# A change to a kernel

A Trainium2 kernel in Tile for eight cores. Each change is traced through the code before it is run; then its result is given, and at the end why.

## The inputs

From the reference program:

~~~python
D_MODEL = 2048
BATCH = 1
SEQ = 256
DEPTH = 2
PLE_DIM = 256
D_FF = 4 * D_MODEL
EPS = 1e-6
SB_HEADS = 8
SB_HEAD_DIM = D_MODEL // (2 * SB_HEADS)
SB_BLOCK = 128
SB_W = SB_HEADS * SB_HEAD_DIM
GLA_HEADS = 8
GLA_DV = D_MODEL // (2 * GLA_HEADS)
GLA_DK = GLA_DV // 2
GLA_GATE_RANK = 16
GLA_TAU = 16.0
GLA_CHUNK = 64
GLA_K = GLA_HEADS * GLA_DK
GLA_V = GLA_HEADS * GLA_DV
AB_SPLITS = [SB_W, 2 * SB_W, 3 * SB_W, 3 * SB_W + GLA_K, 3 * SB_W + 2 * GLA_K,
             3 * SB_W + 2 * GLA_K + GLA_V, 3 * SB_W + 2 * GLA_K + GLA_V + GLA_GATE_RANK]
AB_IN = 3 * SB_W + 2 * GLA_K + 2 * GLA_V + GLA_GATE_RANK
AB_OUT = SB_W + GLA_V
SSD_INNER = 2 * D_MODEL
SSD_HEAD_DIM = 64
SSD_HEADS = SSD_INNER // SSD_HEAD_DIM
SSD_GROUPS = 8
SSD_STATE = 128
SSD_CONV = 4
SSD_CHUNK = 128
SSD_BC = SSD_GROUPS * SSD_STATE
SSD_CONV_DIM = SSD_INNER + 2 * SSD_BC
SSD_IN = SSD_INNER + SSD_CONV_DIM + SSD_HEADS
kernel_name = "hybrid_stickbreak_gla_ssd_block"
F32 = jnp.float32
~~~

The reference program's inputs, by name, type and shape, before any split over the cores:

~~~text
x: bfloat16 [1, 256, 2048]
p: bfloat16 [2, 1, 256, 256]
norm_mix: bfloat16 [2, 2048]
norm_mlp: bfloat16 [2, 2048]
ab_w_in: bfloat16 [1, 2048, 6160]
ab_w_gate_up: bfloat16 [1, 16, 512]
ab_b_gate: bfloat16 [1, 512]
ab_gla_norm: bfloat16 [1, 128]
ab_w_out: bfloat16 [1, 2048, 2048]
ssd_w_in: bfloat16 [1, 2048, 10304]
ssd_conv_w: bfloat16 [1, 4, 6144]
ssd_conv_b: bfloat16 [1, 6144]
ssd_dt_bias: bfloat16 [1, 64]
ssd_a_log: bfloat16 [1, 64]
ssd_d: bfloat16 [1, 64]
ssd_norm: bfloat16 [1, 4096]
ssd_w_out: bfloat16 [1, 4096, 2048]
mlp_w_up: bfloat16 [2, 2048, 8192]
mlp_w_down: bfloat16 [2, 8192, 2048]
ple_w_proj: bfloat16 [2, 256, 2048]
ple_w_gate: bfloat16 [2, 2048, 2048]
final_norm: bfloat16 [2048]
~~~

## The kernel

This version passes the check below. Parts that the changes do not touch are left out, as marked.

~~~python
from contextlib import ExitStack
import concourse.bass as bass
from concourse import mybir
BF = mybir.dt.bfloat16
F32 = mybir.dt.float32
AF = mybir.ActivationFunctionType
OP = mybir.AluOpType
AX = mybir.AxisListType
C8 = ("core_a", "core_b", "hbm")
GROUPS = [list(range(8))]
D = 2048
EPS = 1e-6
# ... lines 13 to 29 left out
def kernel(tc, ins, outs):
    nc = tc.nc
    V, S, P, T = nc.vector, nc.scalar, nc.gpsimd, nc.tensor
    out = outs[0]
    es = ExitStack()
    with es:
        cp = es.enter_context(tc.tile_pool(name="const", bufs=1))
# ... lines 37 to 39 left out
        a1 = ph1.enter_context(tc.tile_pool(name="ph1", bufs=2))
        pp = es.enter_context(tc.tile_pool(name="psum", bufs=8, space=bass.MemoryType.PSUM))
        def psum(shape, dt=F32):
            return pp.tile(shape, dt, name="ps", tag="ps")
        def bc(ap_, shape):
            return ap_.to_broadcast(shape)
        def rcv_tile(w=256):
            big_ = ap.tile([128, 8 * 258], BF, name="rcv", tag="rcv", bufs=4)
# ... lines 48 to 54 stand in the diff
                                  mybir.DependencyInfo(mybir.DependencyClass.Sync, mybir.DependencyReason.DATA),
                                  reason="pace weight loads")
            chain.append(i)
            return i
        def rowsrc(a):
            return a.rearrange("(k p) c -> p k c", p=128)
        def sdma(out_ap, in_ap):
            nc.sync.dma_start(out=out_ap, in_=in_ap)
        def load_blk(shape, tag, src, kstep, cstep, bufs=None, name=None):
            w = wp.tile(shape, BF, name=name or tag, tag=tag, bufs=bufs)
            for c in range(0, shape[2], cstep):
# ... lines 66 to 87 stand in the diff
        sdma(wgu[16:17, :], ins["ab_b_gate"][:, :])
        wdma(win[:, :, GQ:GQ + 64], wsrc[:, :, bass.ds(pid * 64 + 3072, 64)], 3)
        wdma(win[:, :, SQ:SQ + 128], wsrc[:, :, bass.ds(pid * 128, 128)], 3)
        xo = []
        for t in range(2):
            xo_t = a1.tile([128, 256], BF, name="xo_t")
            sdma(xo_t[:], ins["x"][0, t * 128:(t + 1) * 128, bass.ds(pid * 256, 256)])
            xo.append(xo_t)
        wdma(win[:, :, SK:SK + 128], wsrc[:, :, bass.ds(pid * 128 + 1024, 128)], 3)
        prm = cp.tile([64, 128], BF, name="prm")
        V.memset(prm[:], 0.0)
        sdma(prm[16:20, :], ins["norm_mlp"].rearrange("l (j p) -> (l j) p", p=128))
        sdma(prm[20:22, :], ins["norm_mix"][1, bass.ds(pid * 256, 256)].rearrange("(j p) -> j p", p=128))
        wdma(win[:, :, GO:GO + 128], wsrc[:, :, bass.ds(pid * 128 + 5136, 128)], 3)
        sdma(prm[23:27, :], ins["ssd_norm"][0].rearrange("(j p) -> j p", p=128))
        cw = ins["ssd_conv_w"][0]
        for k in range(2):
            sdma(prm[27 + k * 6:31 + k * 6, :], cw[k, bass.ds(pid * 512, 512)].rearrange("(j p) -> j p", p=128))
        wdma(win[:, :, SV:SV + 128], wsrc[:, :, bass.ds(pid * 128 + 2048, 128)], 3)
        for k in range(2, 4):
            sdma(prm[27 + k * 6:31 + k * 6, :], cw[k, bass.ds(pid * 512, 512)].rearrange("(j p) -> j p", p=128))
        for i in range(2):
# ... lines 110 to 121 stand in the diff
        sdma(wproj[:], ins["ple_w_proj"].rearrange("l (k p) c -> p l k c", p=128))
# ... lines 123 to 137 stand in the diff
        identf = cp.tile([128, 128], F32, name="identf")
        P.memset(identf[:], 0.0)
        aff(identf[:], [[-1, 128]], OP.not_equal, 1.0, 0, 1)
        identb = cp.tile([128, 128], BF, name="identb")
        V.tensor_copy(identb[:], identf[:])
        onesf = cp.tile([128, 128], F32, name="onesf")
        V.memset(onesf[:], 1.0)
        onesb = cp.tile([128, 128], BF, name="onesb")
        V.memset(onesb[:], 1.0)
        neghalf = cp.tile([128, 1], F32, name="neghalf")
        V.memset(neghalf[:], -0.5)
# ... lines 149 to 160 left out
        V.tensor_scalar(out=big[:], in0=ge_rc[:], scalar1=1e30, scalar2=None, op0=OP.mult)
        nbig = cp.tile([128, 128], BF, name="nbig")
        V.tensor_scalar(out=nbig[:], in0=ge_rc[:], scalar1=-1e30, scalar2=None, op0=OP.mult)
        lebd = cp.tile([128, 128], F32, name="lebd")
# ... lines 165 to 169 left out
        cumT = cp.tile([128, 128], F32, name="cumT")
        V.tensor_scalar(out=cumT[:], in0=lebd[:], scalar1=-1.0 / 16, scalar2=None, op0=OP.mult)
        sfxT = cp.tile([128, 128], F32, name="sfxT")
        V.tensor_scalar(out=sfxT[:], in0=gtbd[:], scalar1=-1.0 / 16, scalar2=None, op0=OP.mult)
        le8 = cp.tile([128, 128], F32, name="le8")
        V.tensor_scalar(out=le8[:], in0=le_rc[:], scalar1=0.125, scalar2=None, op0=OP.mult)
        sgn = cp.tile([128, 1], F32, name="sgn")
        V.memset(sgn[0:64, :], 1.0)
        V.memset(sgn[64:128, :], -1.0)
# ... lines 179 to 222 stand in the diff
                cc.wait_inc(cc.sems[0], inc, acquire=[dst[:]])
        def a2a(t, dst, src):
            with tc.collective(replica_groups=GROUPS, shared_outs=[dst[:]], sems=1, stream=f"m{t}") as cc:
                inc = cc.remote_dma_broadcast_einops(dst[:], src[:], remote_sem=cc.sems[0], rearrange="R p S f -> S p R f")
                cc.wait_inc(cc.sems[0], inc, acquire=[dst[:]])
        def gather_stat(t, src):
            dst = ap.tile([128, 8, 1], F32, name="statg", bufs=4)
            with tc.collective(replica_groups=GROUPS, shared_outs=[dst[:]], sems=1, stream=f"s{t}") as cc:
                inc = cc.remote_dma_broadcast_einops(dst[:], src[:], remote_sem=cc.sems[0], repeat="R p f -> S p R f")
                cc.wait_inc(cc.sems[0], inc, acquire=[dst[:]])
            return dst
        def tok_stat(src):
            sq = ap.tile([128, 2, 128], BF, name="sqh", bufs=1)
            S.activation(sq[:], src[:], AF.Square)
            ps = psum([128, 1])
            for j in range(2):
                T.matmul(ps[:], lhsT=sq[:, j, :], rhs=onesb[:, 0:1], start=(j == 0), stop=(j == 1))
            st = ap.tile([128, 1], F32, name="st", bufs=4)
            V.tensor_copy(st[:], ps[:])
            return st
# ... lines 243 to 249 left out
        def spread(r):
            dg = ap.tile([128, 128], F32, name="dg", bufs=1)
            V.tensor_scalar(out=dg[:], in0=identf[:], scalar1=r[:], scalar2=None, op0=OP.mult)
            ps = psum([128, 128])
            T.matmul(ps[:], lhsT=onesf[:], rhs=dg[:], start=True, stop=True)
            rb = ap.tile([128, 128], F32, name="rb", bufs=4)
            S.copy(rb[:], ps[:])
            return rb
        def proj_fm(c0, m, tk, ps_ap):
            for k in range(16):
                T.matmul(ps_ap, lhsT=win[:, k, c0:c0 + m], rhs=xT[:, k, tk], start=(k == 0), stop=(k == 15))
        def proj_tm(c0, n, t, ps_ap):
            for k in range(16):
                T.matmul(ps_ap, lhsT=xT[:, k, t * 128:(t + 1) * 128], rhs=win[:, k, c0:c0 + n],
# ... lines 264 to 354 stand in the diff
            T.matmul(zp[:, i, :], lhsT=skT[:, tks[b]], rhs=sqT[:, tks[q]], start=True, stop=(b != q))
            if b == q:
                T.matmul(zp[:, i, :], lhsT=identb[:], rhs=nbig[:], start=False, stop=True)
        sp = a1.tile([128, 3, 128], F32, name="s_sp", bufs=1)
        V.tensor_scalar(out=sp[:], in0=zp[:], scalar1=40.0, scalar2=None, op0=OP.min)
# ... lines 360 to 365 stand in the diff
            if b == q:
                T.matmul(cps[:, i, :], lhsT=identb[:], rhs=big[:], start=False, stop=False)
# ... lines 368 to 398 stand in the diff
                T.matmul(ops[:, t, :], lhsT=sv[QK[i][1]][:], rhs=w_[:, i, :], start=(i == bl[0]), stop=(i == bl[-1]))
            V.tensor_copy(pays[t][:, 0:128], ops[:, t, :])
            og_ = rcv_tile()
            gather(t, og_, pays[t])
            hg.append(og_)
        prmT = cp.tile([128, 64], F32, name="prmT")
        pps = psum([128, 64], BF)
        T.transpose(pps[:], prm[:], identb[0:64, 0:64])
        V.tensor_copy(prmT[:], pps[:])
        for t in range(2):
            ps = psum([128, 2, 128], BF)
            for j in range(2):
# ... lines 411 to 416 stand in the diff
            for t in range(2):
                for k in range(2):
                    T.transpose(ps[:, k, tks[t]], ptok[:, l, t, k * 128:(k + 1) * 128], identb[:])
            pT = a1.tile([128, 2, 256], BF, name="pT")
            S.copy(pT[:], ps[:])
            pTs.append(pT)
        hpp = cp.tile([128, 2, 256], F32, name="hpp")
        ps2 = psum([128, 2, 256])
        for j in range(2):
            for k in range(2):
                T.matmul(ps2[:, j, :], lhsT=wproj[:, 0, k, j * 128:(j + 1) * 128], rhs=pTs[0][:, k, :],
                         start=(k == 0), stop=(k == 1))
        S.activation(hpp[:], ps2[:], AF.Copy, scale=0.5)
        hppt = cp.tile([128, 2, 256], F32, name="hppt")
        ps2 = psum([128, 2, 256])
        for t in range(2):
# ... lines 433 to 489 stand in the diff
                ps = psum([128, 4, 128])
                for m in range(4):
                    mm_ = b * 4 + m
                    for k in range(16):
# ... lines 494 to 502 stand in the diff
                payr[t] = ap.tile([128, 8, 256], BF, name="payr", tag="payr", bufs=2)
            pay = payr[t]
            for b in banks:
                ps = psum([128, 4, 128])
                for m in range(4):
                    mm_ = b * 4 + m
                    for k in range(8):
                        T.matmul(ps[:, m, :], lhsT=dn[l][:, k, mm_ * 128:(mm_ + 1) * 128], rhs=act[t][:, k, :],
                                 start=(k == 0), stop=(k == 7))
                V.tensor_tensor(out=pay[:, 2 * b:2 * b + 2, :].rearrange("p s (j f) -> p (s j) f", j=2), in0=ps[:],
                                in1=bc(r2[t][:].unsqueeze(1), [128, 4, 128]), op=OP.mult)
            if banks[-1] == 3:
                rc = rcv_tile()
                a2a(t, rc, pay)
                rcv[t] = rc
        def mlp_sum(l, t):
# ... lines 519 to 521 left out
            pay = ap.tile([128, 256], BF, name="pay", tag="pay", bufs=4)
            hv = h[t][:].rearrange("p j f -> p (j f)")
            V.tensor_tensor(out=pay[:], in0=ps[:], in1=hv, op=OP.add)
            rc = rcv_tile()
# ... lines 526 to 539 left out
        def ple_gate(t):
            ps = psum([128, 2, 128])
            for m in range(2):
                for k in range(16):
                    T.matmul(ps[:, m, :], lhsT=wg[0][:, k, m * 128:(m + 1) * 128],
                             rhs=rcv[t][:, k // 2, (k % 2) * 128:(k % 2 + 1) * 128], start=(k == 0), stop=(k == 15))
            th = ap.tile([128, 2, 128], F32, name="th", bufs=1)
            S.activation(th[:], ps[:], AF.Tanh, scale=0.5)
            V.tensor_tensor(out=th[:], in0=th[:], in1=hpp[:, :, tks[t]], op=OP.mult)
# ... lines 549 to 555 stand in the diff
        a_neg = cp.tile([128, 8], F32, name="a_neg")
        S.activation(a_neg[:], rowf[:, 8:16], AF.Exp)
        V.tensor_scalar(out=a_neg[:], in0=a_neg[:], scalar1=-1.0, scalar2=None, op0=OP.mult)
        dhalf = cp.tile([128, 8], F32, name="dhalf")
# ... lines 560 to 575 stand in the diff
        pss_ = [None]
        def fm(t, c0, ps_ap):
            for k in range(16):
                T.matmul(ps_ap, lhsT=ssi[:, k, c0:c0 + 128],
                         rhs=rcv[t][:, k // 2, (k % 2) * 128:(k % 2 + 1) * 128], start=(k == 0), stop=(k == 15))
        def tm(t, rhs, ps_ap):
            for k in range(16):
                T.matmul(ps_ap, lhsT=rcv[t][:, k // 2, (k % 2) * 128:(k % 2 + 1) * 128],
# ... lines 584 to 601 left out
        def in_dt(t):
# ... lines 603 to 622 left out
            da = a2.tile([128, 8], F32, name="d_da", bufs=2)
# ... lines 624 to 645 left out
        def conv(t):
            xc = xcs[t]
            xs2 = a2.tile([128, 6, 128], BF, name="xs2", bufs=2)
            for i0, n in ((4, 2), (0, 4)):
                ps = psum([128, 4, 128])
                for i in range(n):
                    for k in range(4):
                        T.matmul(ps[:, i, :], lhsT=diag[:, k * 6 + i0 + i, :], rhs=xc[:, i0 + i, k:k + 128],
                                 start=(k == 0), stop=False)
                    T.matmul(ps[:, i, :], lhsT=diag[:, 24 + i0 + i, :], rhs=onesb[:], start=False, stop=True)
                tn = a2.tile([128, 4, 128], F32, name="c_tn", tag="f2k", bufs=2)
                S.activation(tn[:, 0:n, :], ps[:, 0:n, :], AF.Tanh, scale=0.5)
# ... lines 658 to 665 stand in the diff
                V.tensor_tensor(out=dm[:], in0=bc(gt_rc[:].unsqueeze(1), [128, 4, 128]),
                                in1=bc(da[:, b * 4:b * 4 + 4].unsqueeze(2), [128, 4, 128]), op=OP.mult)
                ps = psum([128, 4, 128])
# ... lines 669 to 674 stand in the diff
            dec = a2.tile([128, 8], F32, name="dec", bufs=1)
            S.activation(dec[:], psm[:, 128:136], AF.Exp)
            cbm = a2.tile([128, 128], BF, name="cbm", bufs=1)
            V.tensor_tensor(out=cbm[:], in0=psm[:, 0:128], in1=le8[:], op=OP.mult)
            pst = psum([128, 4, 128], BF)
            for i in range(4):
                T.transpose(pst[:, i, :], xs2[:, i, :], identb[:])
            xtk = a2.tile([128, 8, 64], BF, name="xtk", bufs=1)
            S.copy(xtk[:].rearrange("p h e -> p (h e)"), pst[:].rearrange("p i f -> p (i f)"))
            V.tensor_tensor(out=ee[:], in0=ee[:], in1=bc(cbm[:].unsqueeze(1), [128, 8, 128]), op=OP.mult)
# ... lines 685 to 707 left out
            sy = ap.tile([128, 1], F32, name="st", bufs=4)
# ... lines 709 to 723 left out
        def ssd_out(t):
            yT = yTs[t]
            pay = ap.tile([128, 8, 256], BF, name="payr", tag="payr", bufs=2)
            for b in range(4):
                ps = psum([128, 4, 128])
                for m in range(4):
                    mm_ = b * 4 + m
                    for k in range(4):
                        T.matmul(ps[:, m, :], lhsT=wso[k // 2][:, k % 2, mm_ * 128:(mm_ + 1) * 128], rhs=yT[:, k, :],
                                 start=(k == 0), stop=(k == 3))
                dst = pay[:, 2 * b:2 * b + 2, :].rearrange("p s (j f) -> p (s j) f", j=2)
                if b % 2 == 0:
                    S.copy(dst, ps[:])
                else:
                    V.tensor_copy(dst, ps[:])
            rc = rcv_tile()
            a2a(t, rc, pay)
            rcv[t] = rc
        def ssd_sum(t):
            rb = spread(rstd_tok(stg[t], 4096, -0.5))
            ps = psum([128, 2, 128])
            for r in range(8):
                T.matmul(ps[:].rearrange("p j f -> p (j f)"), lhsT=identb[:], rhs=rcv[t][:, r, :], start=(r == 0), stop=(r == 7))
            hn = ap.tile([128, 2, 128], F32, name="h", tag="h", bufs=4)
# ... lines 748 to 778 stand in the diff
                T.matmul(ps[:], lhsT=rcv[t][:, k // 2, (k % 2) * 128:(k % 2 + 1) * 128], rhs=wg[1][:, k, :],
                         start=(k == 0), stop=(k == 15))
            th = ap.tile([128, 256], F32, name="th", bufs=1)
            S.activation(th[:], ps[:], AF.Tanh, scale=0.5)
            V.tensor_tensor(out=th[:], in0=th[:], in1=hppt[:, t, :], op=OP.mult)
            hn = ap.tile([128, 256], F32, name="hn", tag="h", bufs=4)
            V.tensor_tensor(out=hn[:], in0=th[:], in1=hq[t][:], op=OP.add)
            pay = ap.tile([128, 129], F32, name="payf", bufs=2)
            jy = ap.tile([128, 256], BF, name="pay", tag="pay", bufs=4)
            S.activation(jy[:], hn[:], AF.Square, accum_out=pay[:, 128:129])
            V.tensor_tensor(out=pay[:, 0:128].bitcast(BF), in0=hn[:], in1=gfin[:], op=OP.mult)
            rc = ap.tile([128, 8, 129], F32, name="rcf", tag="rcv", bufs=4)
# ... lines 791 to 805 left out
~~~

## The check

Each version is built for the chip and then run in the instruction-level simulator with its race detector on. The run must end, and the outputs must be finite and agree with the reference within bounds. A version can fail by a data race, a semaphore race, a deadlock, NaN or inf, wrong values, a read of memory that it has not written, or a refusal by the build. The simulator fills memory that was never written with NaN and refuses most reads of bytes that still belong to an earlier tile. Tile gives a tile its slot at its first write; tiles of one tag take their slots in the order in which the code first writes them, while other ready work may be reordered; a deadlock over slots is found when the kernel is built.

## Change 1, to the kernel above

~~~diff
--- before.py
+++ after.py
@@ -48,7 +48,7 @@
             return big_[:, 0:8 * w].rearrange("p (r f) -> p r f", r=8)
         S.preload_act_table_set("natural_log_exp_and_others")
         chain = []
-        def wdma(out_ap, in_ap, depth=2):
+        def wdma(out_ap, in_ap, depth=4):
             i = nc.sync.dma_start(out=out_ap, in_=in_ap)
             if len(chain) >= depth:
                 tc.add_manual_dep(i.ins, chain[-depth].ins.name,
@@ -66,22 +66,21 @@
                 for k in range(0, shape[1], kstep):
                     wdma(w[:, k:k + kstep, c:c + cstep], src[:, k:k + kstep, c:c + cstep])
             return w
-        xs = []
-        x_t = ap.tile([128, 8 * 258], BF, name="rcv", tag="rcv", bufs=4)[:, 0:D]
-        sdma(x_t[:], ins["x"][0, 0:128, :])
-        xs.append(x_t)
+        def xload(t):
+            x_t = ap.tile([128, 8 * 258], BF, name="rcv", tag="rcv", bufs=4)[:, 0:D]
+            sdma(x_t[:], ins["x"][0, t * 128:(t + 1) * 128, :])
+            return x_t
+        xs = [xload(0)]
         g0r = cp.tile([32, 128], BF, name="g0r")
+        sdma(g0r[0:16, :], ins["norm_mix"][0].rearrange("(k p) -> k p", p=128))
+        sdma(g0r[16:17, :], ins["ab_gla_norm"][:, :])
+        xs.append(xload(1))
         pid = nc.sync.partition_id()
         win = wp.tile([128, 16, 784], BF, name="win", tag="W1")
         wsrc = ins["ab_w_in"][0].rearrange("(k p) c -> p k c", p=128)
         GQ, GK, GV, GL, SQ, SK, GO, SV = 0, 64, 128, 256, 272, 400, 528, 656
-        sdma(g0r[0:16, :], ins["norm_mix"][0].rearrange("(k p) -> k p", p=128))
-        sdma(g0r[16:17, :], ins["ab_gla_norm"][:, :])
         wdma(win[:, :, GL:GL + 16], wsrc[:, :, 5120:5136], 3)
         wdma(win[:, :, GK:GK + 64], wsrc[:, :, bass.ds(pid * 64 + 3584, 64)], 3)
-        x_t = ap.tile([128, 8 * 258], BF, name="rcv", tag="rcv", bufs=4)[:, 0:D]
-        sdma(x_t[:], ins["x"][0, 128:256, :])
-        xs.append(x_t)
         wdma(win[:, :, GV:GV + 128], wsrc[:, :, bass.ds(pid * 128 + 4096, 128)], 3)
         wgu = cp.tile([32, 64], BF, name="wgu")
         sdma(wgu[0:16, :], ins["ab_w_gate_up"][0])
@@ -110,12 +109,14 @@
             sdma(prm[31 + i:31 + i + 19:6, :], cw[:, bass.ds(pid * 128 + 4096 + 1024 * i, 128)])
         wout = wp.tile([128, 16, 256], BF, name="wout", tag="w8", bufs=4)
         wos = rowsrc(ins["ab_w_out"][0])
-        wdma(wout[:, 0:8, :], wos[:, 0:8, :])
+        for k in range(0, 8, 4):
+            wdma(wout[:, k:k + 4, :], wos[:, k:k + 4, :])
         cbv = ins["ssd_conv_b"][0]
         sdma(prm[51:55, :], cbv[bass.ds(pid * 512, 512)].rearrange("(j p) -> j p", p=128))
         sdma(prm[55:56, :], cbv[bass.ds(pid * 128 + 4096, 128)].rearrange("(j p) -> j p", p=128))
         sdma(prm[56:57, :], cbv[bass.ds(pid * 128 + 5120, 128)].rearrange("(j p) -> j p", p=128))
-        wdma(wout[:, 8:16, :], wos[:, 8:16, :])
+        for k in range(8, 16, 4):
+            wdma(wout[:, k:k + 4, :], wos[:, k:k + 4, :])
         ptok = a1.tile([128, 2, 2, 256], BF, name="ptok", bufs=1)
         sdma(ptok[:], ins["p"][:, 0].rearrange("l (t q) c -> q l t c", q=128))
         wproj = a1.tile([128, 2, 2, 256], BF, name="wproj", bufs=1)
@@ -123,15 +124,15 @@
         up = [None, None]
         dn = [None, None]
         wg = [None, None]
-        up[0] = load_blk([128, 16, 1024], "up", rowsrc(ins["mlp_w_up"][0]), 8, 256)
+        up[0] = load_blk([128, 16, 1024], "up", rowsrc(ins["mlp_w_up"][0]), 4, 256)
         rows_b = cp.tile([128, 24], BF, name="rows_b")
         sdma(rows_b[:, 0:8], ins["ssd_dt_bias"][0].partition_broadcast(128))
         sdma(rows_b[:, 8:16], ins["ssd_a_log"][0].partition_broadcast(128))
         sdma(rows_b[:, 16:24], ins["ssd_d"][0].partition_broadcast(128))
         gfin = cp.tile([128, 256], BF, name="gfin")
         sdma(gfin[:], ins["final_norm"][:].partition_broadcast(128))
-        dn[0] = load_blk([128, 8, 2048], "dn", rowsrc(ins["mlp_w_down"][0]), 8, 256)
-        wg[0] = load_blk([128, 16, 256], "w8", rowsrc(ins["ple_w_gate"][0]), 8, 256, bufs=4, name="wg")
+        dn[0] = load_blk([128, 8, 2048], "dn", rowsrc(ins["mlp_w_down"][0]), 4, 256)
+        wg[0] = load_blk([128, 16, 256], "w8", rowsrc(ins["ple_w_gate"][0]), 4, 256, bufs=4, name="wg")
         def aff(tile_ap, pattern, cmp, fill, base, cm):
             P.affine_select(out=tile_ap, in_=tile_ap, pattern=pattern, compare_op=cmp, fill=fill, base=base,
                             channel_multiplier=cm)
@@ -179,44 +180,35 @@
         qsc = cp.tile([128, 1], F32, name="qsc")
         V.memset(qsc[0:64, :], 0.125)
         V.memset(qsc[64:128, :], 1.0)
-        ga = []
-        for t in range(2):
-            g_ = a1.tile([32, 128], BF, name="ga", bufs=2)
-            V.memset(g_[:], 1.0)
-            ga.append(g_)
+        ga = a1.tile([32, 256], BF, name="ga", bufs=1)
+        V.memset(ga[:], 1.0)
         g0T = cp.tile([128, 32], F32, name="g0T")
         pps = psum([128, 32], BF)
         T.transpose(pps[:, 0:17], g0r[0:17, :], identb[0:17, 0:17])
         V.tensor_copy(g0T[:, 0:17], pps[:, 0:17])
         xT = a1.tile([128, 16, 256], BF, name="xT", bufs=1)
         h = [None, None]
+        r0 = []
+        for t in range(2):
+            for q in range(4):
+                ps = psum([128, 4, 128], BF)
+                for k in range(4):
+                    kk = q * 4 + k
+                    T.transpose(ps[:, k, :], xs[t][:, kk * 128:(kk + 1) * 128], identb[:])
+                if q != 3:
+                    V.tensor_tensor(out=xT[:, q * 4:(q + 1) * 4, t * 128:(t + 1) * 128], in0=ps[:],
+                                    in1=bc(g0T[:, q * 4:(q + 1) * 4].unsqueeze(2), [128, 4, 128]), op=OP.mult)
+                else:
+                    for k in range(4):
+                        S.activation(xT[:, 12 + k, t * 128:(t + 1) * 128], ps[:, k, :], AF.Copy, scale=g0T[:, 12 + k:13 + k])
         for t in range(2):
             junk = ap.tile([128, D], BF, name="junk", tag="payr", bufs=2)
-            ss = ap.tile([128, 2], F32, name="ss")
-            S.activation(junk[:, 0:1024], xs[t][:, 0:1024], AF.Square, accum_out=ss[:, 0:1])
-            V.scalar_tensor_tensor(out=junk[:, 1024:2048], in0=xs[t][:, 1024:2048], scalar=1.0, in1=xs[t][:, 1024:2048],
-                                   op0=OP.mult, op1=OP.mult, accum_out=ss[:, 1:2])
-            lr = ap.tile([128, 1], F32, name="lr")
-            V.tensor_tensor(out=lr[:], in0=ss[:, 0:1], in1=ss[:, 1:2], op=OP.add)
-            V.tensor_scalar(out=lr[:], in0=lr[:], scalar1=1.0 / D, scalar2=EPS, op0=OP.mult, op1=OP.add)
-            S.activation(lr[:], lr[:], AF.Ln)
-            r0 = ap.tile([128, 1], F32, name="r0")
-            S.activation(r0[:], lr[:], AF.Exp, scale=-0.5)
-            xn = xs[t]
-            V.tensor_scalar(out=xn[:], in0=xs[t][:], scalar1=r0[:], scalar2=None, op0=OP.mult)
-            for q in range(2):
-                ps = psum([128, 8, 128], BF)
-                for k in range(8):
-                    kk = q * 8 + k
-                    T.transpose(ps[:, k, :], xn[:, kk * 128:(kk + 1) * 128], identb[:])
-                if q == 0:
-                    V.tensor_tensor(out=xT[:, q * 8:(q + 1) * 8, t * 128:(t + 1) * 128], in0=ps[:],
-                                    in1=bc(g0T[:, q * 8:(q + 1) * 8].unsqueeze(2), [128, 8, 128]), op=OP.mult)
-                else:
-                    V.tensor_tensor(out=xT[:, 8:12, t * 128:(t + 1) * 128], in0=ps[:, 0:4, :],
-                                    in1=bc(g0T[:, 8:12].unsqueeze(2), [128, 4, 128]), op=OP.mult)
-                    for k in range(4, 8):
-                        S.activation(xT[:, 8 + k, t * 128:(t + 1) * 128], ps[:, k, :], AF.Copy, scale=g0T[:, 8 + k:9 + k])
+            ss = ap.tile([128, 1], F32, name="ss")
+            S.activation(junk[:], xs[t][:], AF.Square, accum_out=ss[:])
+            V.tensor_scalar(out=ss[:], in0=ss[:], scalar1=1.0 / D, scalar2=EPS, op0=OP.mult, op1=OP.add)
+            r_ = ap.tile([128, 1], F32, name="r0")
+            P.tensor_tensor(out=r_[:], in0=ss[:], in1=neghalf[:], op=OP.pow)
+            r0.append(r_)
         def gather(t, dst, src, small=None):
             with tc.collective(replica_groups=GROUPS, shared_outs=[dst[:]], sems=1, stream=f"m{t}") as cc:
                 inc = cc.remote_dma_broadcast_einops(dst[:], src[:], remote_sem=cc.sems[0], repeat="R p f -> S p R f")
@@ -264,91 +256,99 @@
                          start=(k == 0), stop=(k == 15))
         sc = 128 ** -0.5
         tks = [slice(0, 128), slice(128, 256)]
-        egq, ke, vg = [], [], []
+        V2 = [128, 2, 128]
+        def two(ap_):
+            return ap_.rearrange("p (t f) -> p t f", t=2)
+        pst_, vg, ke = [], [], []
+        gl_s = a1.tile([128, 2, 16], BF, name="gl_s", bufs=1)
         for t in range(2):
             ps = psum([128, 512])
             proj_tm(GK, 208, t, ps[:, 0:208])
-            gl_s = a1.tile([128, 16], BF, name="gl_s")
-            V.tensor_copy(gl_s[:], ps[:, 192:208])
-            psx = psum([128, 128], BF)
-            T.transpose(psx[0:16, :], gl_s[:], identb[:])
-            V.tensor_copy(ga[t][0:16, :], psx[0:16, :])
-            T.matmul(ps[:, 256:320], lhsT=ga[t][0:17, :], rhs=wgu[0:17, :], start=True, stop=True)
+            V.tensor_scalar(out=gl_s[:, t, :], in0=ps[:, 192:208], scalar1=r0[t][:], scalar2=None, op0=OP.mult)
             v_ = a1.tile([128, 128], BF, name="g_v")
-            S.copy(v_[:], ps[:, 64:192])
+            S.activation(v_[:], ps[:, 64:192], AF.Copy, scale=r0[t][:])
             vg.append(v_)
-            mm = a1.tile([128, 64], F32, name="g_m")
-            V.tensor_scalar(out=mm[:], in0=ps[:, 256:320], scalar1=-40.0, scalar2=None, op0=OP.max)
-            S.activation(mm[:], mm[:], AF.Exp, scale=-1.0)
-            S.activation(mm[:], mm[:], AF.Ln, bias=1.0)
-            spg = a1.tile([128, 2, 64], F32, name="g_sp")
-            V.scalar_tensor_tensor(out=spg[:], in0=bc(ps[:, 256:320].unsqueeze(1), [128, 2, 64]), scalar=-1.0,
-                                   in1=bc(mm[:].unsqueeze(1), [128, 2, 64]), op0=OP.mult, op1=OP.max)
-            ps2 = psum([128, 512])
-            T.matmul(ps2[:, 0:128], lhsT=spg[:].rearrange("p a b -> p (a b)"), rhs=cumT[:], start=True, stop=True)
-            T.matmul(ps2[:, 128:192], lhsT=sfxT[:], rhs=spg[:, 0, :], start=True, stop=True)
-            e1 = a1.tile([128, 128], F32, name="g_eg")
-            S.activation(e1[:], ps2[:, 0:128], AF.Exp, scale=sgn[:])
-            e3 = a1.tile([128, 64], F32, name="g_esf")
-            S.activation(e3[:], ps2[:, 128:192], AF.Exp)
+            pst_.append(ps)
+        psx = psum([128, 2, 128], BF)
+        for t in range(2):
+            T.transpose(psx[0:16, t, :], gl_s[:, t, :], identb[:])
+        V.tensor_copy(two(ga[0:16, :]), psx[0:16, :, :])
+        psg = psum([128, 2, 64])
+        for t in range(2):
+            T.matmul(psg[:, t, :], lhsT=ga[0:17, tks[t]], rhs=wgu[0:17, :], start=True, stop=True)
+        mm = a1.tile([128, 2, 64], F32, name="g_m", bufs=1)
+        V.tensor_scalar(out=mm[:], in0=psg[:], scalar1=-40.0, scalar2=None, op0=OP.max)
+        S.activation(mm[:], mm[:], AF.Exp, scale=-1.0)
+        S.activation(mm[:], mm[:], AF.Ln, bias=1.0)
+        spg = a1.tile([128, 2, 2, 64], F32, name="g_sp", bufs=1)
+        for i in range(2):
+            V.scalar_tensor_tensor(out=spg[:, :, i, :], in0=psg[:], scalar=-1.0, in1=mm[:], op0=OP.mult, op1=OP.max)
+        psr = psum(V2)
+        for t in range(2):
+            dg = ap.tile([128, 128], F32, name="dg", bufs=1)
+            V.tensor_scalar(out=dg[:], in0=identf[:], scalar1=r0[t][:], scalar2=None, op0=OP.mult)
+            T.matmul(psr[:, t, :], lhsT=onesf[:], rhs=dg[:], start=True, stop=True)
+        rb0 = a1.tile([128, 256], F32, name="rb0", bufs=1)
+        S.copy(rb0[:], psr[:].rearrange("p t f -> p (t f)"))
+        psq = psum([128, 256])
+        proj_fm(GQ, 128, slice(0, 256), psq[:])
+        psc = psum([128, 512])
+        for t in range(2):
+            T.matmul(psc[:, tks[t]], lhsT=spg[:, t].rearrange("p a b -> p (a b)"), rhs=cumT[:], start=True, stop=True)
+        for t in range(2):
+            T.matmul(psc[:, 256 + t * 64:320 + t * 64], lhsT=sfxT[:], rhs=spg[:, t, 0, :], start=True, stop=True)
+        egq = a1.tile([128, 256], F32, name="g_eg", tag="t1b", bufs=1)
+        S.activation(egq[:], psc[:, 0:256], AF.Exp, scale=sgn[:])
+        egr = a1.tile([128, 256], F32, name="g_egr", tag="t1a", bufs=1)
+        V.scalar_tensor_tensor(out=egr[:], in0=egq[:], scalar=qsc[:], in1=rb0[:], op0=OP.mult, op1=OP.mult)
+        e3 = a1.tile([128, 2, 64], F32, name="g_esf", bufs=1)
+        S.activation(e3[:], psc[:, 256:384].rearrange("p (t f) -> p t f", t=2), AF.Exp)
+        qd = a1.tile([64, 256], BF, name="g_qd", bufs=1)
+        V.tensor_tensor(out=qd[:], in0=psq[0:64, :], in1=egr[0:64, :], op=OP.mult)
+        ki = a1.tile([64, 256], BF, name="g_ki", bufs=1)
+        V.tensor_tensor(out=ki[:], in0=psq[64:128, :], in1=egr[64:128, :], op=OP.mult)
+        for t in range(2):
             k_ = a1.tile([128, 64], BF, name="g_ke")
-            V.tensor_tensor(out=k_[:], in0=ps[:, 0:64], in1=e3[:], op=OP.mult)
-            egq.append(e1)
+            V.scalar_tensor_tensor(out=k_[:], in0=pst_[t][:, 0:64], scalar=r0[t][:], in1=e3[:, t, :], op0=OP.mult, op1=OP.mult)
             ke.append(k_)
-        qd, ki = [], []
-        for t in range(2):
-            ps = psum([128, 128])
-            proj_fm(GQ, 128, tks[t], ps[:])
-            q_ = a1.tile([64, 128], BF, name="g_qd")
-            V.scalar_tensor_tensor(out=q_[:], in0=ps[0:64, :], scalar=0.125, in1=egq[t][0:64, :], op0=OP.mult, op1=OP.mult)
-            k_ = a1.tile([64, 128], BF, name="g_ki")
-            V.tensor_tensor(out=k_[:], in0=ps[64:128, :], in1=egq[t][64:128, :], op=OP.mult)
-            qd.append(q_)
-            ki.append(k_)
-        state = None
-        ogn = []
-        for t in range(2):
-            scp = psum([128, 512])
-            T.matmul(scp[:, 0:128], lhsT=ki[t][:], rhs=qd[t][:], start=True, stop=True)
-            scT = a1.tile([128, 128], BF, name="g_sc")
-            V.tensor_tensor(out=scT[:], in0=scp[:, 0:128], in1=lebd[:], op=OP.mult)
-            og = psum([128, 128])
-            T.matmul(og[:], lhsT=vg[t][:], rhs=scT[:], start=True, stop=False)
-            for c in range(2):
-                cs = slice(c * 64, (c + 1) * 64)
-                if state is not None:
-                    T.matmul(og[:, cs], lhsT=state_b[:], rhs=qd[t][:, cs], start=False, stop=(c == 1))
-                if not (t == 1 and c == 1):
-                    T.matmul(scp[0:64, 128 + c * 128:256 + c * 128], lhsT=ke[t][cs, :], rhs=vg[t][cs, :], start=True, stop=True)
-                    ns = a1.tile([64, 128], F32, name="g_st")
-                    if state is None:
-                        V.tensor_copy(ns[:], scp[0:64, 128 + c * 128:256 + c * 128])
-                    else:
-                        V.scalar_tensor_tensor(out=ns[:], in0=state[:], scalar=egq[t][0:64, c * 64 + 63:c * 64 + 64],
-                                               in1=scp[0:64, 128 + c * 128:256 + c * 128], op0=OP.mult, op1=OP.add)
-                    state = ns
-                    state_b = a1.tile([64, 128], BF, name="g_stb")
-                    V.tensor_copy(state_b[:], ns[:])
-            sq = a1.tile([128, 128], BF, name="g_sq")
-            S.activation(sq[:], og[:], AF.Square)
-            T.matmul(scp[:, 384:512], lhsT=onesb[:], rhs=sq[:], start=True, stop=True)
-            rr = a1.tile([128, 128], F32, name="g_rr")
-            V.tensor_scalar(out=rr[:], in0=scp[:, 384:512], scalar1=1.0 / 128, scalar2=EPS, op0=OP.mult, op1=OP.add)
-            S.activation(rr[:], rr[:], AF.Ln)
-            S.activation(rr[:], rr[:], AF.Exp, scale=-0.5)
-            o_ = a1.tile([128, 128], F32, name="g_on")
-            V.tensor_tensor(out=o_[:], in0=og[:], in1=rr[:], op=OP.mult)
-            ogn.append(o_)
         sqT = a1.tile([128, 256], BF, name="sqT", bufs=1)
         nsqT = a1.tile([128, 256], BF, name="nsqT", bufs=1)
         skT = a1.tile([128, 256], BF, name="skT", bufs=1)
         ps = psum([128, 256])
         proj_fm(SQ, 128, slice(0, 256), ps[:])
-        S.activation(sqT[:], ps[:], AF.Copy, scale=sc)
-        S.activation(nsqT[:], ps[:], AF.Copy, scale=-sc)
+        V.scalar_tensor_tensor(out=sqT[:], in0=ps[:], scalar=sc, in1=rb0[:], op0=OP.mult, op1=OP.mult)
+        V.tensor_scalar(out=nsqT[:], in0=sqT[:], scalar1=-1.0, scalar2=None, op0=OP.mult)
+        scp = psum(V2)
+        for t in range(2):
+            T.matmul(scp[:, t, :], lhsT=ki[:, tks[t]], rhs=qd[:, tks[t]], start=True, stop=True)
+        dst_ = psum([128, 3, 128])
+        for c in range(3):
+            cs = slice((c % 2) * 64, (c % 2) * 64 + 64)
+            T.matmul(dst_[0:64, c, :], lhsT=ke[c // 2][cs, :], rhs=vg[c // 2][cs, :], start=True, stop=True)
+        scT = a1.tile(V2, BF, name="g_sc", bufs=1)
+        V.tensor_tensor(out=scT[:], in0=scp[:], in1=bc(lebd[:].unsqueeze(1), V2), op=OP.mult)
+        st_b = a1.tile([64, 3, 128], BF, name="g_stb", bufs=1)
+        state = None
+        for c in range(3):
+            ns = a1.tile([64, 128], F32, name="g_st")
+            if c == 0:
+                V.tensor_copy(ns[:], dst_[0:64, 0, :])
+            else:
+                V.scalar_tensor_tensor(out=ns[:], in0=state[:], scalar=egq[0:64, c * 64 + 63:c * 64 + 64],
+                                       in1=dst_[0:64, c, :], op0=OP.mult, op1=OP.add)
+            S.copy(st_b[:, c, :], ns[:])
+            state = ns
         ps = psum([128, 256])
         proj_fm(SK, 128, slice(0, 256), ps[:])
-        V.tensor_copy(skT[:], ps[:])
+        V.tensor_tensor(out=skT[:], in0=ps[:], in1=rb0[:], op=OP.mult)
+        og = psum([128, 256])
+        for t in range(2):
+            T.matmul(og[:, tks[t]], lhsT=vg[t][:], rhs=scT[:, t, :], start=True, stop=False)
+            for c in range(1 - t, 2):
+                T.matmul(og[:, t * 128 + c * 64:t * 128 + c * 64 + 64], lhsT=st_b[:, t * 2 + c - 1, :],
+                         rhs=qd[:, t * 128 + c * 64:t * 128 + c * 64 + 64], start=False, stop=(c == 1))
+        sq = a1.tile([128, 256], BF, name="g_sq", bufs=1)
+        S.activation(sq[:], og[:], AF.Square)
         QK = [(0, 0), (1, 0), (1, 1)]
         zp = psum([128, 3, 128])
         for i, (q, b) in enumerate(QK):
@@ -360,6 +360,10 @@
         S.activation(sp[:], sp[:], AF.Exp)
         S.activation(sp[:], sp[:], AF.Ln, bias=1.0)
         V.tensor_tensor(out=sp[:], in0=zp[:], in1=sp[:], op=OP.max)
+        rrp = psum([128, 256])
+        T.matmul(rrp[:], lhsT=onesb[:], rhs=sq[:], start=True, stop=True)
+        psg = psum([128, 256])
+        proj_fm(GO, 128, slice(0, 256), psg[:])
         cps = psum([128, 3, 128])
         for i, (q, b) in enumerate(QK):
             T.matmul(cps[:, i, :], lhsT=skT[:, tks[b]], rhs=nsqT[:, tks[q]], start=True, stop=False)
@@ -368,31 +372,36 @@
             if i == 1:
                 T.matmul(cps[:, i, :], lhsT=onesf[:], rhs=sp[:, 2, :], start=False, stop=False)
             T.matmul(cps[:, i, :], lhsT=ge_rc[:], rhs=sp[:, i, :], start=False, stop=True)
+        rr = a1.tile([128, 256], F32, name="g_rr", tag="t1b", bufs=1)
+        V.tensor_scalar(out=rr[:], in0=rrp[:], scalar1=1.0 / 128, scalar2=EPS, op0=OP.mult, op1=OP.add)
+        S.activation(rr[:], rr[:], AF.Ln)
+        S.activation(rr[:], rr[:], AF.Exp, scale=-0.5)
+        ogn = a1.tile([128, 256], F32, name="g_on", bufs=1)
+        V.tensor_tensor(out=ogn[:], in0=og[:], in1=rr[:], op=OP.mult)
         w_ = a1.tile([128, 3, 128], BF, name="s_w", bufs=1)
         S.activation(w_[:], cps[:], AF.Exp, scale=-1.0)
-        psg = psum([128, 256])
-        proj_fm(GO, 128, slice(0, 256), psg[:])
+        gg = a1.tile([128, 256], F32, name="go_z", tag="t1a", bufs=1)
+        V.tensor_tensor(out=gg[:], in0=psg[:], in1=rb0[:], op=OP.mult)
         m1 = a1.tile([128, 256], F32, name="go_m", bufs=1)
-        V.tensor_scalar(out=m1[:], in0=psg[:], scalar1=-40.0, scalar2=None, op0=OP.max)
+        V.tensor_scalar(out=m1[:], in0=gg[:], scalar1=-40.0, scalar2=None, op0=OP.max)
         S.activation(m1[:], m1[:], AF.Exp, scale=-1.0)
         S.activation(m1[:], m1[:], AF.Ln, bias=1.0)
         S.activation(m1[:], m1[:], AF.Exp, scale=-1.0)
-        g1 = a1.tile([128, 256], F32, name="go_s", bufs=1)
-        V.scalar_tensor_tensor(out=g1[:], in0=psg[:], scalar=g0T[:, 16:17], in1=m1[:], op0=OP.mult, op1=OP.mult)
+        V.scalar_tensor_tensor(out=m1[:], in0=gg[:], scalar=g0T[:, 16:17], in1=m1[:], op0=OP.mult, op1=OP.mult)
         pays = []
         for t in range(2):
             pay = ap.tile([128, 256], BF, name="pay", tag="pay", bufs=4)
-            V.tensor_tensor(out=pay[:, 128:256], in0=ogn[t][:], in1=g1[:, tks[t]], op=OP.mult)
+            V.tensor_tensor(out=pay[:, 128:256], in0=ogn[:, tks[t]], in1=m1[:, tks[t]], op=OP.mult)
             pays.append(pay)
         sv = []
-        ops = psum([128, 2, 128])
         hg = []
         for t in range(2):
             ps = psum([128, 128])
             proj_tm(SV, 128, t, ps[:])
             v_ = a1.tile([128, 128], BF, name="sv")
-            (V.tensor_copy if t == 0 else S.copy)(v_[:], ps[:])
+            V.tensor_scalar(out=v_[:], in0=ps[:], scalar1=r0[t][:], scalar2=None, op0=OP.mult)
             sv.append(v_)
+        ops = psum([128, 2, 128])
         for t in range(2):
             bl = [i for i, (q, b) in enumerate(QK) if q == t]
             for i in bl:
@@ -411,6 +420,29 @@
                 T.transpose(ps[:, j, :], xo[t][:, j * 128:(j + 1) * 128], identb[:])
             h[t] = ap.tile([128, 2, 128], F32, name="h", tag="h", bufs=4)
             S.copy(h[t][:], ps[:])
+        def send(t, hsrc, gcol):
+            pay = ap.tile([128, 256], BF, name="pay", tag="pay", bufs=4)
+            V.tensor_tensor(out=pay[:].rearrange("p (j f) -> p j f", j=2), in0=hsrc[:],
+                            in1=bc(prmT[:, gcol:gcol + 2].unsqueeze(2), [128, 2, 128]), op=OP.mult)
+            rc = rcv_tile()
+            gather(t, rc, pay)
+            rcv[t] = rc
+        def send_stat(t):
+            stg[t] = gather_stat(t, tok_stat(h[t]))
+        rcv = [None, None]
+        stg = [None, None]
+        for t in range(2):
+            ps = psum([128, 2, 128])
+            for m in range(2):
+                for k in range(16):
+                    T.matmul(ps[:, m, :], lhsT=wout[:, k, m * 128:(m + 1) * 128],
+                             rhs=hg[t][:, k % 8, (k // 8) * 128:(k // 8 + 1) * 128], start=(k == 0), stop=(k == 15))
+            hn = ap.tile([128, 2, 128], F32, name="h", tag="h", bufs=4)
+            V.tensor_tensor(out=hn[:], in0=ps[:], in1=h[t][:], op=OP.add)
+            h[t] = hn
+            send(t, hn, 16)
+        for t in range(2):
+            send_stat(t)
         pTs = []
         for l in range(2):
             ps = psum([128, 2, 256], BF)
@@ -433,57 +465,40 @@
             for k in range(2):
                 T.matmul(ps2[:, t, :], lhsT=pTs[1][:, k, tks[t]], rhs=wproj[:, 1, k, :], start=(k == 0), stop=(k == 1))
         S.activation(hppt[:], ps2[:], AF.Copy, scale=0.5)
-        def send_norm(t, hsrc, gcol):
-            pay = ap.tile([128, 256], BF, name="pay", tag="pay", bufs=4)
-            V.tensor_tensor(out=pay[:].rearrange("p (j f) -> p j f", j=2), in0=hsrc[:],
-                            in1=bc(prmT[:, gcol:gcol + 2].unsqueeze(2), [128, 2, 128]), op=OP.mult)
-            rc = rcv_tile()
-            gather(t, rc, pay)
-            st = gather_stat(t, tok_stat(hsrc))
-            return rc, st
-        rcv = [None, None]
-        stg = [None, None]
-        for t in range(2):
-            ps = psum([128, 2, 128])
-            for m in range(2):
-                for k in range(16):
-                    T.matmul(ps[:, m, :], lhsT=wout[:, k, m * 128:(m + 1) * 128],
-                             rhs=hg[t][:, k % 8, (k // 8) * 128:(k // 8 + 1) * 128], start=(k == 0), stop=(k == 15))
-            hn = ap.tile([128, 2, 128], F32, name="h", tag="h", bufs=4)
-            V.tensor_tensor(out=hn[:], in0=ps[:], in1=h[t][:], op=OP.add)
-            h[t] = hn
-            rcv[t], stg[t] = send_norm(t, hn, 16)
         ph1.close()
         a2 = es.enter_context(tc.tile_pool(name="ph2", bufs=1, reuse_waits="tile"))
         ssi = wp.tile([128, 16, 776], BF, name="ssi", tag="W1")
         ssrc = ins["ssd_w_in"][0].rearrange("(k p) c -> p k c", p=128)
         XC, BC_, CC, DT = 0, 512, 640, 768
         wdma(ssi[:, :, DT:DT + 8], ssrc[:, :, bass.ds(pid * 8 + 10240, 8)])
-        for q in range(4):
-            ks = slice(q * 4, q * 4 + 4)
+        for q in range(8):
+            ks = slice(q * 2, q * 2 + 2)
             wdma(ssi[:, ks, XC:XC + 512], ssrc[:, ks, bass.ds(pid * 512 + 4096, 512)])
-        wdma(ssi[:, :, BC_:BC_ + 128], ssrc[:, :, bass.ds(pid * 128 + 8192, 128)])
-        wdma(ssi[:, :, CC:CC + 128], ssrc[:, :, bass.ds(pid * 128 + 9216, 128)])
+        for c0, s0 in ((BC_, 8192), (CC, 9216)):
+            for ks in (slice(0, 8), slice(8, 16)):
+                wdma(ssi[:, ks, c0:c0 + 128], ssrc[:, ks, bass.ds(pid * 128 + s0, 128)])
         wz = []
         for q in range(2):
             wz_ = wp.tile([128, 8, 512], BF, name="wz", tag="w8", bufs=4)
-            for q2 in range(2):
-                wdma(wz_[:, q2 * 4:q2 * 4 + 4, :],
-                     ssrc[:, q * 8 + q2 * 4:q * 8 + q2 * 4 + 4, bass.ds(pid * 512, 512)])
+            for q2 in range(4):
+                wdma(wz_[:, q2 * 2:q2 * 2 + 2, :],
+                     ssrc[:, q * 8 + q2 * 2:q * 8 + q2 * 2 + 2, bass.ds(pid * 512, 512)])
             wz.append(wz_)
-        up[1] = load_blk([128, 16, 1024], "up", rowsrc(ins["mlp_w_up"][1]), 8, 256)
+        up[1] = load_blk([128, 16, 1024], "up", rowsrc(ins["mlp_w_up"][1]), 4, 256)
         wso = []
         wos2 = rowsrc(ins["ssd_w_out"][0])
         def load_wso():
             for q in range(2):
                 w = wp.tile([128, 2, 2048], BF, name="wso", tag="w8", bufs=4)
                 for k in range(2):
-                    wdma(w[:, k, :], wos2[:, 2 * q + k, :])
+                    for c in range(0, D, 1024):
+                        wdma(w[:, k, c:c + 1024], wos2[:, 2 * q + k, c:c + 1024])
                 wso.append(w)
         act = [None, None]
         r2 = [None, None]
         hq = [None, None]
         payr = [None, None]
+        mark = [None]
         def mlp_up(l, t):
             a = ap.tile([128, 8, 128], BF, name="act")
             for b in range(2):
@@ -494,9 +509,12 @@
                         T.matmul(ps[:, m, :], lhsT=up[l][:, k, mm_ * 128:(mm_ + 1) * 128],
                                  rhs=rcv[t][:, k // 2, (k % 2) * 128:(k % 2 + 1) * 128], start=(k == 0), stop=(k == 15))
                 rl = ap.tile([128, 4, 128], BF, name="relu")
-                S.activation(rl[:], ps[:], AF.Relu)
+                rl_i = S.activation(rl[:], ps[:], AF.Relu)
+                if b == 0:
+                    mark[0] = rl_i
                 V.tensor_tensor(out=a[:, b * 4:b * 4 + 4, :], in0=rl[:], in1=rl[:], op=OP.mult)
             act[t] = a
+        def mlp_r2(t):
             r2[t] = spread(rstd_tok(stg[t], D, -1))
         def mlp_down(l, t, banks):
             if banks[0] == 0:
@@ -549,7 +567,7 @@
             hn = ap.tile([128, 2, 128], F32, name="h", tag="h", bufs=4)
             V.tensor_tensor(out=hn[:], in0=th[:], in1=hq[t][:], op=OP.add)
             h[t] = hn
-            rcv[t], stg[t] = send_norm(t, hn, 20)
+            send(t, hn, 20)
         mlp_up(0, 0)
         rowf = cp.tile([128, 24], F32, name="rowf")
         V.tensor_copy(rowf[:], rows_b[:])
@@ -560,16 +578,22 @@
         V.tensor_scalar(out=dhalf[:], in0=rowf[:, 16:24], scalar1=0.5, scalar2=None, op0=OP.mult)
         diag = a2.tile([128, 30, 128], BF, name="diag")
         for i in range(30):
-            V.tensor_scalar(out=diag[:, i, :], in0=identb[:], scalar1=prmT[:, 27 + i:28 + i], scalar2=None, op0=OP.mult)
+            di = V.tensor_scalar(out=diag[:, i, :], in0=identb[:], scalar1=prmT[:, 27 + i:28 + i], scalar2=None, op0=OP.mult)
+            tc.add_manual_dep(di.ins, mark[0].ins.name,
+                              mybir.DependencyInfo(mybir.DependencyClass.Sync, mybir.DependencyReason.DATA),
+                              reason="after the first up bank")
+        mlp_r2(0)
         mlp_up(0, 1)
+        mlp_r2(1)
         mlp_down(0, 0, (0, 1, 2, 3))
         mlp_down(0, 1, (0, 1))
         mlp_sum(0, 0)
-        mlp_down(0, 1, (2, 3))
+        mlp_down(0, 1, (2,))
         ple_gate(0)
-        mlp_sum(0, 1)
+        mlp_down(0, 1, (3,))
+        send_stat(0)
         load_wso()
-        dn[1] = load_blk([128, 8, 2048], "dn", rowsrc(ins["mlp_w_down"][1]), 8, 256)
+        dn[1] = load_blk([128, 8, 2048], "dn", rowsrc(ins["mlp_w_down"][1]), 4, 256)
         xcs, dts, das, zss, rhs_ = [None] * 2, [None] * 2, [None] * 2, [None] * 2, [None] * 2
         rst, rbs, xs2s, y2s, yTs = [None] * 2, [None] * 2, [None] * 2, [None] * 2, [None] * 2
         rb_m = [None, None]
@@ -658,8 +682,9 @@
                 V.scalar_tensor_tensor(out=xs2[:, i0:i0 + n, :], in0=tn[:, 0:n, :], scalar=1.0, in1=ps[:, 0:n, :],
                                        op0=OP.add, op1=OP.mult)
             xs2s[t] = xs2
-        def ssd_core(t):
-            xs2, da = xs2s[t], das[t]
+        ees = [None, None]
+        def ssd_seg(t):
+            da = das[t]
             ee = a2.tile([128, 8, 128], BF, name="ee", bufs=1)
             for b in range(2):
                 dm = a2.tile([128, 4, 128], F32, name="dm", tag="f2k", bufs=2)
@@ -669,6 +694,9 @@
                 for i in range(4):
                     T.matmul(ps[:, i, :], lhsT=dm[:, i, :], rhs=le_rc[:], start=True, stop=True)
                 S.activation(ee[:, b * 4:b * 4 + 4, :], ps[:], AF.Exp)
+            ees[t] = ee
+        def ssd_y(t):
+            xs2, da, ee = xs2s[t], das[t], ees[t]
             psm = psum([128, 512])
             T.matmul(psm[:, 0:128], lhsT=xs2[:, 4, :], rhs=xs2[:, 5, :], start=True, stop=True)
             T.matmul(psm[:, 128:136], lhsT=(gt_rc if t == 0 else le_rc)[:], rhs=da[:], start=True, stop=True)
@@ -748,31 +776,39 @@
             V.tensor_tensor(out=hn[:], in0=ps[:], in1=bc(rb[:].unsqueeze(1), [128, 2, 128]), op=OP.mult)
             V.tensor_tensor(out=hn[:], in0=hn[:], in1=h[t][:], op=OP.add)
             h[t] = hn
-            rcv[t], stg[t] = send_norm(t, hn, 18)
+            send(t, hn, 18)
         in_x(0)
-        ple_gate(1)
+        mlp_sum(0, 1)
         in_dt(0)
         in_bc(0)
+        ple_gate(1)
+        conv(0)
+        send_stat(1)
+        ssd_seg(0)
         in_z(0)
-        conv(0)
+        ssd_y(0)
         in_x(1)
         in_dt(1)
-        ssd_core(0)
         in_bc(1)
+        wg[1] = load_blk([128, 16, 256], "w8", rowsrc(ins["ple_w_gate"][1]), 4, 256, bufs=4, name="wg")
+        conv(1)
+        ssd_out(0)
+        ssd_seg(1)
         in_z(1)
-        wg[1] = load_blk([128, 16, 256], "w8", rowsrc(ins["ple_w_gate"][1]), 8, 256, bufs=4, name="wg")
-        ssd_out(0)
-        conv(1)
-        ssd_core(1)
+        ssd_y(1)
         ssd_sum(0)
         ssd_out(1)
+        send_stat(0)
         mlp_up(1, 0)
         ssd_sum(1)
+        mlp_r2(0)
+        send_stat(1)
         mlp_up(1, 1)
+        mlp_r2(1)
         mlp_down(1, 0, (0, 1, 2, 3))
-        mlp_down(1, 1, (0, 1))
+        mlp_down(1, 1, (0, 1, 2))
         mlp_sum(1, 0)
-        mlp_down(1, 1, (2, 3))
+        mlp_down(1, 1, (3,))
         def ple_last(t):
             ps = psum([128, 256])
             for k in range(16):
~~~

### Trace

**1. Hunks in order.**
- `wdma` default depth goes from 2 to 4.
- `xload` replaces inline x loads (tag `rcv`, 4 slots). The `g0r` loads move up.
- `wout`, `up`, `dn`, `wg` load in smaller pieces.
- `ga` becomes one [32,256] tile. `xT` is built from raw x; `r0` comes from Square plus a GpSimd `pow`.
- The projection/GLA block merges both token tiles; `r0`/`rb0` scale after the projections.
- `rrp` and GO `psg` now stand ahead of `cps`. `rr`/`egq` share tag `t1b`, `gg`/`egr` share `t1a`. `m1` is updated in place; SV is scaled.
- `send_norm` becomes `send` plus `send_stat`. The wout stage moves before `pTs`.
- `ssi`, `wz`, `up[1]`, `wso`, `dn[1]`, `wg[1]` load in smaller pieces.
- `mlp_up` records `mark`; `mlp_r2` splits off; `diag` gets a manual edge.
- `ssd_core` splits into `ssd_seg` and `ssd_y`; the tail calls are reordered.

**2. Loads.** Is every byte still loaded? `wout` takes k=0,4 then 8,12. `up` takes k=0,4,8,12 for each of four c. `ssi` takes q=0..7, `ks` 0:2 up to 14:16, and BC/CC take halves 0:8 and 8:16. `wz` takes q2=0..3 in twos, source q*8+q2*2. `wso` takes c=0 and 1024. All ranges are covered once. The depth only paces; readers wait on the writes they touch through Tile.

**3. x path.** `g0r` rows 0:17 are written before `g0r[0:17, :]` is transposed. For t=0, q=0..2 VectorE writes `xT` 0:12; q=3 ScalarE writes 12..15. Each [128,4,128] BF tile is 1 KiB, inside one bank, with even contiguous transpose runs. `junk` is fully written by Square. `r_` is `P.tensor_tensor(... in1=neghalf[:], op=OP.pow)`: both operands are SBUF fp32, and `neghalf` is memset to -0.5 earlier. GpSimd touches no PSUM here. The Trainium skill does not list `pow` for this engine; the printed code does not show another user of `neghalf`. This leaves a small build risk.

**4. Slots of `r0`.** Both `r0` tiles live until SV. `ap` is opened in left-out lines, but `act` in the same pool, without bufs, likely holds two: `mlp_up(0, 1)` writes `act[1]` before `mlp_down(0, 0, ...)` reads `act[0]`. So the pool default is likely at least 2.

**5. Is the scale applied everywhere?** `gl_s`, `v_`, `k_` and `sv` use `r0[t]` with tokens on partitions. `rb0` is ones times diag(r0), so each column holds its token's r0; `egr`, `sqT`, `skT` and `gg` use it. `nsqT` is minus `sqT`. `qsc` gives 0.125 on rows 0:64 and 1 on 64:128, so `qd` keeps its 0.125 and `ki` has none. Nothing is missed or scaled twice.

**6. Gate.** `ga` is memset to 1, then rows 0:16 are overwritten through `two(...)`, shape [16,2,128]; row 16 stays at one for the bias row. `psg` is [128,2,64]. `spg[:, t]` flattens to 128 columns for `cumT`. `psc` uses 0:256 and 256:384 of 512 columns. Each VectorE instruction here has at most one PSUM tensor.

**7. State recurrence.** c=0: `ke[0][0:64]`, copied, to `st_b` 0. c=1: decay column 127. c=2: `ke[1][0:64]`, decay column 191, which is column 63 of tile 1. Readers: t=0,c=1 takes index 0; t=1,c=0 takes 1; t=1,c=1 takes 2. All three are right. `g_st` has two slots and each `ns` needs only its predecessor.

**8. Two groups in `og`'s bank.** Could t=1's `start=True` clear bits that t=0 still needs? By the Trainium skill's PSUM page it clears the whole bank's bits, not data. t=0 issues its start, then c=1 on 64:128, and only afterwards t=1 starts at 128:256. t=1 then accumulates 128:192 and 192:256 with its own bits set. No later accumulation reaches columns 0:128. TensorE queue order holds for the same bank, and matmuls complete in program order. The sums stand.

**9. PSUM slots.** First-write order: pst0, pst1, psx, psg, psr, psq, psc, SQ: eight. `scp` is the ninth and takes psx, released by the `ga` copy. `dst_` follows on psg, SK on psr (copied to `rb0`). `og` takes pst0 or another freed one; `k_` frees the pst tiles before it. At `cps` the live ones are at most og, zp, rrp, psg, cps. No first write waits on a later tile.

**10. Shared tags.** `rr` waits for `egq`'s readers: `egr` and `ns`. Those precede og, sq, rrp, rr. `gg` waits for `qd`, `ki`. There is no cycle. Space: `g_rr` and `go_s` drop 2 KiB, `rb0` and `t1a` add 2 KiB, `g_stb` adds 256 B; small growth.

**11. `rcv` slots.** Order: x0, x1, hg0, hg1, send0, send1, a2a0, mlp_sum0, then ple send0 (9), a2a1 (10), mlp_sum1 (11), ple send1 (12). Number 9 takes send0's slot, read by `mlp_up(0, 0)`; 10 takes send1's; 11 takes a2a0's; 12 takes the slot that `ple_gate(0)` reads. Number 13, in `ssd_out(0)`, takes the slot of 10, last read by `mlp_sum(0, 1)`, which is earlier. No slot waits on a later reader.

**12. Names over time.** `mlp_down(0, 1, (3,))` sets `rcv[1]`; `mlp_sum(0, 1)` then `ple_gate(1)` read and replace it; `in_x(1)` follows. `send_stat(0)` precedes `in_x(0)`/`in_dt(0)`; `send_stat(1)` precedes `in_dt(1)`. In the second layer each `mlp_r2` follows its `send_stat` and precedes `mlp_down`. `ssd_sum(0)` reads `stg[0]` before the new `send_stat(0)`; the line that sets it in `ssd_y` is left out. Streams `m{t}` and `s{t}` each keep their own order, identical on all cores.

**13. `h` slots.** Tiles 5..8 are ple h0, ple h1 and the two `hn` of `ssd_sum`. Tile 7 takes hn0's slot, whose readers are tok_stat and the first sum. `send_stat` always sees the intended `h[t]`.

**14. `wg[1]` before `in_z(1)`.** Tag `w8`: wout, wg0, wz0, wz1, wso0, wso1, wg1. wg1 takes wz0's slot, whose last reader is presumably `in_z(1)`, later in the code. Is that a cycle? The release depends on all accessors, and other ready work may pass a blocked write. `in_z(1)` needs no later load; `ssd_out(0)` needs `wso`, freed by `ple_gate(1)`, which needs neither `wso` nor `dn[1]`. In chain order wg1 comes last, and only `ple_last` reads it. There is no cycle in the printed lines.

**15. `mark` and splits.** `mlp_up(0, 0)` sets `mark[0]` before the `diag` loop; the Relu depends on the gather, not on `diag`. `ee` has one slot: `ssd_y(0)` consumes it before `ssd_seg(1)`. `f2k` tiles are short-lived. `mlp_down` with (2,), (3,) or (0,1,2) still allocates at bank 0 and sends at bank 3.

**16. Forecast.** Nothing traced breaks. The riskiest new access is `og`'s second start in a shared bank, closed by the t-major issue order of step 8. Next is the early `wg[1]` load, closed by step 14. The leftover doubt lies in the left-out `in_*` bodies and in the build's slot search. The version should pass.

Verdict before the run: it passes the check (chance of passing: 80 in 100).

### Result

The version failed with a data race.

~~~text
concourse.bass_interp.WorkerRaceCondition: Worker process crashed during simulation: 1 (exit code 1), 2 (exit code 1), 3 (exit code 1), 4 (exit code 1), 5 (exit code 1), 6 (exit code 1), 7 (exit code 1), 8 (exit code 1)
Worker 1 raised bass_rust.PsumBankConflict: PSUM bank conflict (core 0): PE WRITE(ps_447) and the earlier PE WRITE(ps_447) both use PSUM bank 4, partitions 0-31, and nothing orders them: the earlier instruction is PE instruction #214 and engine PE is only synchronized with PE instructions through #176. PSUM collision: two Tensor Engine matmuls from different row tiles (stationary operands at SBUF partitions 0 and 64, tiling mode 64x64) write the same PSUM bank quadrant (partitions 0-63 and 0-63) without ordering. The PE array runs different row tiles of one tiling mode concurrently; on trn2 th [cut]
Prior Instruction I-448 :  PE Matmult out=[dt.float32@ps_447_set:[[384, 64], [1, 128]]] in=[dt.bfloat16@g_v_341_set:[[128, 64], [1, 128]], dt.bfloat16@g_ke_418_set:[[64, 64], [1, 64]]] start_tensor_calc=True stop_tensor_calc=True tile_size=(64, 64) tile_position=(0, 0) ldweights=False  layer=timed_kernel
Current Instruction I-449 :  PE Matmult out=[dt.float32@ps_447_set+128:[[384, 64], [1, 128]]] in=[dt.bfloat16@g_v_341_set+8192:[[128, 64], [1, 128]], dt.bfloat16@g_ke_418_set+4096:[[64, 64], [1, 64]]] start_tensor_calc=True stop_tensor_calc=True tile_size=(64, 64) tile_position=(64, 0) ldweights=False  layer=timed_kernel
Prior Instruction Traceback:
File "kernel.py", line 327, in kernel
T.matmul(dst_[0:64, c, :], lhsT=ke[c // 2][cs, :], rhs=vg[c // 2][cs, :], start=True, stop=True)
Current Instruction Traceback:
File "kernel.py", line 327, 
~~~

## Trying a fix

No step of the trace found this. I-448 and I-449 come from the matmul into `dst_` (ps_447): c=0 reads `ke[0]` and `vg[0]` at partitions 0:64, tile_position (0, 0), and c=1 reads them at 64:128, tile_position (64, 0). Both write partitions 0:64 of one bank. Tile leaves these two TensorE writes to queue order, which does not order different row tiles of one tiling mode. Before the change, the state's copy and the `og` matmul that read `state_b` stood between c=0 and c=1, so PE had waited. Change 1 issues all three back to back; c=1 then c=2 has the same slip. A wait or an explicit drain between them, or separate banks, would repair it. One PSUM tile per row tile keeps the batching: c=0 and c=2 share one, c=1 gets the other. The remaining printed K=64 matmuls start at partition 0.

~~~diff
--- before.py
+++ after.py
@@ -322,8 +322,8 @@
         for t in range(2):
             T.matmul(scp[:, t, :], lhsT=ki[:, tks[t]], rhs=qd[:, tks[t]], start=True, stop=True)
-        dst_ = psum([128, 3, 128])
+        dst_ = [psum([128, 2, 128]) for _ in range(2)]
         for c in range(3):
             cs = slice((c % 2) * 64, (c % 2) * 64 + 64)
-            T.matmul(dst_[0:64, c, :], lhsT=ke[c // 2][cs, :], rhs=vg[c // 2][cs, :], start=True, stop=True)
+            T.matmul(dst_[c % 2][0:64, c // 2, :], lhsT=ke[c // 2][cs, :], rhs=vg[c // 2][cs, :], start=True, stop=True)
         scT = a1.tile(V2, BF, name="g_sc", bufs=1)
         V.tensor_tensor(out=scT[:], in0=scp[:], in1=bc(lebd[:].unsqueeze(1), V2), op=OP.mult)
@@ -333,8 +333,8 @@
             ns = a1.tile([64, 128], F32, name="g_st")
             if c == 0:
-                V.tensor_copy(ns[:], dst_[0:64, 0, :])
+                V.tensor_copy(ns[:], dst_[0][0:64, 0, :])
             else:
                 V.scalar_tensor_tensor(out=ns[:], in0=state[:], scalar=egq[0:64, c * 64 + 63:c * 64 + 64],
-                                       in1=dst_[0:64, c, :], op0=OP.mult, op1=OP.add)
+                                       in1=dst_[c % 2][0:64, c // 2, :], op0=OP.mult, op1=OP.add)
             S.copy(st_b[:, c, :], ns[:])
             state = ns
~~~

Two live PSUM tiles never share a bank, so c=0 and c=1, and c=1 and c=2, no longer meet; c=0 and c=2 use one row tile, where queue order suffices. The pool's 8 slots gain one more claimant. Its first write needs only tiles whose readers stand earlier, and both new tiles are read before `SK`, so no cycle is expected. The main doubt is a later fault that this early stop hid, likely in the reordered tail. Chance of passing: 80 in 100.

The patched version passed the check.

The run confirms that separate PSUM tiles remove the fault, and no second fault showed, so the forecast's main doubt did not come true; the patched version was not run on a chip. The patch cures the fault without making one product wait for another; like any tile of the pool, the added one may have to wait for its slot. It gives up one more of the 8 PSUM slots for a time, and half of the columns of the tile for c=1 stay unused. No other printed place needs the same mending.

## Why change 1 failed

The deciding rule stands in the Trainium skill's PSUM page: different row tiles may not access one bank at the same time, and software must order them. Disjoint columns do not help.

The hazard is real on trn2: the page reports error 1004 for two row tiles writing one bank × quadrant at four or more fp32 columns per matmul, and here there are 128. This kernel itself was not run on a chip.

The trace in hindsight. Step 7 stopped short: what it says of the recurrence holds. It quoted c=0 as "`ke[0][0:64]`" and checked the recurrence's indices, but not the tile positions that `cs` gives three adjacent matmuls into one `dst_`. The slice `cs`, the shape `psum([128, 3, 128])` (1,536 bytes per partition, one bank) and the output `dst_[0:64, c, :]` were all printed.

Step 8 took "TensorE queue order holds for the same bank" as a rule without row tiles. For `og` it needed the tiles named: the first matmul contracts 128 partitions, the later ones 64 from `st_b` and `qd`, both starting at partition 0, so they are not different row tiles of one mode. The broad sentence hid the exception.

The removed loop was a pointer: it too put both products in `scp[0:64, ...]`, and step 7 did not ask what was lost when VectorE's copy of the first product out of `scp` no longer stood between them. Step 16's "Nothing traced breaks" and its forecast were false, and it ranked `og` riskiest. Step 13 left `send(t, hn, 16)` out of the readers of hn0, which has no effect here because that read comes earlier.

The patched version keeps the batched products and the recurrence that step 7 checked; the tile that each product goes to is what differs.

To carry over. When matmuls are batched into one PSUM bank, write down for each the start partition and height of the contraction; any two from different row tiles of one tiling mode into the same quadrants, adjacent or not, need an order between them, even on one engine and at disjoint columns, or a bank for each row tile.
